# A change to a kernel

A Trainium2 kernel in raw Bass. Each change is traced through the code before it is run; then its result is given, and at the end why.

## The inputs

From the reference program:

~~~python
D_MODEL = 1024
BATCH = 1
SEQ = 256
DEPTH = 2
CHUNK = 64
Q_BLOCK = 128
N_A_LAYERS = DEPTH // 2
N_B_LAYERS = DEPTH - N_A_LAYERS
SSM_GROUP = 16
SSM_GROUPS = D_MODEL // SSM_GROUP
SSM_STATE = 64
DT_MIN = 0.001
DT_MAX = 0.1
N_HEADS = 16
QK_NOPE_DIM = 64
QK_ROPE_DIM = 32
V_HEAD_DIM = 64
Q_LORA_RANK = 256
KV_LORA_RANK = 256
ROPE_THETA = 10000.0
ATTN_SCALE = 1.0 / math.sqrt(QK_NOPE_DIM + QK_ROPE_DIM)
D_FF = ((8 * D_MODEL + 3 * 256 - 1) // (3 * 256)) * 256
EPS = 1e-6
HEAD_DIM = 64
MEM_LEN = 256
MEM_HEADS = 4
MEM_W = MEM_HEADS * HEAD_DIM
MIX_W = D_MODEL
BR_W = MIX_W - MEM_W
A_HEADS = BR_W // HEAD_DIM
B_HEADS = BR_W // (2 * HEAD_DIM)
LORA_W = 64
LORA_A = 64
N_A = DEPTH // 2
N_B = DEPTH - N_A
A_SHIFT = 3 * BR_W + LORA_W + LORA_A
A_IN = A_SHIFT + BR_W + 2 * MEM_W
B_IN = 2 * BR_W + 2 * MEM_W
NORM_EPS = 1e-6
LNX_EPS = 64e-5
_drawn_inputs = setup_inputs
def setup_inputs(seed=0):
    out = dict(first_inputs(seed))
    for name, value in second_inputs(seed + 1).items():
        if name != "x":
            out[name + "_2"] = value
    return out
def setup_inputs(seed=0):
    import zlib
    import numpy as np
    out = dict(_drawn_inputs(seed))
    spreads = {}
    factors = {'norm1_g': 7.839,
     'norm2_g': 2.709,
     's5_lam_re': 200.0,
     's5_b_glu': 8.0,
     'kv_ada_b': 3.423,
     'kv_norm_g': 8.0,
     'kv_a_norm_g': 8.0,
     'k_nope_norm_g': 8.0,
     'k_rope_norm_g': 8.0,
     'mla_q_norm_g': 8.0,
     'mla_q_nope_norm_g': 8.0,
     'mla_q_rope_norm_g': 8.0,
     'mem_norm_2': 8.0,
     'a_lnx_b_2': 22.008,
     'b_lam_k1_2': 25.53,
     'post_norm_2': 2.799,
     'a_w2_2': 8.0,
     'a_a0_2': 8.0,
     'a_a2_2': 3.308,
     'a_k_k_2': 8.0,
     'a_k_a_2': 8.0,
     'a_r_k_2': 2.908,
     'a_lnx_w_2': 8.0,
     'kv_norm_2': 8.0,
     'b_lam_q2_2': 2.921,
     'b_lam_k2_2': 32.109,
     'b_subln_2': 22.161}
    for name, (base, spread) in spreads.items():
        noise = np.random.default_rng([zlib.crc32(name.encode()), seed]).standard_normal(out[name].shape)
        drawn = base * np.exp(spread * noise) if base else spread * noise
        out[name] = __import__('jax').numpy.asarray(drawn.astype(out[name].dtype))
    for name, factor in factors.items():
        out[name] = (out[name] * factor).astype(out[name].dtype)
    return out
~~~

## The kernel

This version passes the check below. Parts that the changes do not touch are left out, as marked.

~~~python
from contextlib import ExitStack
import math
import numpy as np
import concourse.bass as bass
from concourse import mybir
F32 = mybir.dt.float32
I32 = mybir.dt.int32
ALU = mybir.AluOpType
ACT = mybir.ActivationFunctionType
AX_X = mybir.AxisListType.X
P = 128
T = 256
D = 1024
KC = D // P
# ... lines 15 to 21 left out
BJ = 8
# ... lines 23 to 30 left out
MW = 256
# ... lines 32 to 45 left out
PANEL = 2048
ARING = 2
EARLY = 20
WIDE = 20
HALF = 1024
# ... lines 51 to 68 left out
def shape_constants():
# ... lines 70 to 100 left out
    for l in range(6):
        b = 1 << l
        hi, lo = t[None, :], row[:, None]
# ... lines 104 to 114 left out
    at, cols = {}, 0
    for n, a in parts.items():
        at[n] = (cols, a.shape[1])
        cols += a.shape[1]
    return at, np.concatenate([np.asarray(a, np.float32) for a in parts.values()], axis=1)
CONST_AT, CONSTANTS = shape_constants()
# ... lines 121 to 134 left out
    at, counts = {}, []
# ... lines 136 to 142 left out
def blocks_kernel(nc, a, constants, out):
    ctx = ExitStack()
    with ctx:
# ... lines 146 to 154 left out
        hT = sb("hT", KC * T)
        sq = sb("sq", KC * T)
        stat = sb("stat", 4 * T)
        ring = sb("ring", RING * PANEL)
        aring = sb("aring", ARING * PANEL)
        acc = sb("acc", PANEL)
        arena = sb("arena", ARENA)
# ... lines 162 to 165 left out
        def done(name):
            if name not in sems:
                sems[name] = ctx.enter_context(nc.semaphore(name))
            return sems[name]
# ... lines 170 to 187 left out
            def signals(self, name):
                made[name] = made.get(name, 0) + 1
                self.last = (done(name), made[name])
                return done(name), 1
# ... lines 192 to 204 left out
        def filled_at(key):
            b, n = use[key]
            return filled[b], n
# ... lines 208 to 214 left out
        def carve(base, n):
            return arena[:, base:base + n]
# ... lines 217 to 220 left out
        VEC_AT, VEC_N = vector_rows()
        VEC_LOADS = [sum(x[0] == i for x in VEC_AT.values()) for i in range(3)]
        def col(name, j):
            i, r, _ = VEC_AT[name]
            return vec[:, i * P + r + j:i * P + r + j + 1]
        def cols(name, j, k):
            i, r, _ = VEC_AT[name]
# ... lines 228 to 232 left out
        ADA_BLOCKS = [(0, 0, PANEL), (0, PANEL, PANEL), (0, 2 * PANEL, HALF), (0, 2 * PANEL + HALF, HALF),
# ... lines 234 to 287 left out
        row_late = rows[:, :]
# ... lines 289 to 299 left out
        def ada_slot(i):
            if i < WIDE:
                return ADA_SLOTS[i], ADA_SLOTS[:i + 1].count(ADA_SLOTS[i])
            slot = i % ARING
            earlier = ADA_SLOTS.count(slot)
            return slot, earlier + (i - WIDE) // ARING + 1
        def ada_here(i):
# ... lines 307 to 313 stand in the diff
            return bank_of(("ada", blk))[:, 0:ada_width(blk)].rearrange("p (x y n) -> p y x n", y=4, n=32)[:, :, :, 0]
        def ada_place(blk):
            layer, at, n = ADA_BLOCKS[blk]
            at = 96 if layer == "kv" else 48 * layer + at // P
            return at, n // P
        def ada_taken(i):
            blk, ks = ADA_PANELS[i]
            if i >= EARLY:
                return done("ada_used"), i - EARLY + 1
# ... lines 323 to 332 left out
        NGU = FF // P
        NDN = NGU // 2
        hid = carve(ARENA - FF // P * T, FF // P * T).rearrange("p (n t) -> p n t", t=T)
        m1 = Carver(2 * (2 * T + 2 * MW))
# ... lines 337 to 347 left out
        h_sums = halves(KC * T).rearrange("p (x k t) -> p x k t", x=4, t=P)
        first_sum, third_sum = [[halves(T).rearrange("p (m t) -> p m t", t=P) for _ in range(2)] for _ in range(2)]
        up_rows = [halves(2 * T).rearrange("p (m t) -> p m t", t=T) for _ in range(2)]
        latent = [m1(2 * T).rearrange("p (k t) -> p k t", t=T) for _ in range(2)]
        latent_tok = [m1(2 * RKV).rearrange("p (b n) -> p b n", n=RKV) for _ in range(2)]
        krope_tok = m1(2 * DR).rearrange("p (b n) -> p b n", n=DR)
        k_tok1, q_tok1 = [m1(2 * H1 * DQK).rearrange("p (b h n) -> p b h n", b=2, n=DQK) for _ in range(2)]
        v1 = m1(2 * D).rearrange("p (b n) -> p b n", n=D)
        HEADS_AT = m1.o
        qh = m1(H1 * T).rearrange("p (h t) -> p h t", t=T)
        kh = m1(H1 * T).rearrange("p (h t) -> p h t", t=T)
# ... lines 359 to 366 stand in the diff
        pos_f = m1(2)
        turned = m1(2 * H1 * DR).rearrange("p (m h n) -> p m h n", m=2, n=DR)
        latent_ss = m1(3 * 6).rearrange("p (m n) -> p m n", n=6)
        head_ss = m1(3 * 96).rearrange("p (m b n) -> p m b n", b=2, n=48)
        pslots = m1(SLOTS * T).rearrange("p (i t) -> p i t", t=T)
        tslots = m1(6 * T).rearrange("p (i t) -> p i t", t=T)
        soft = m1(3 * 32).rearrange("p (m u) -> p m u", u=32)
        e2 = Carver()
        mem_nat = aring[:, 0:2 * D].rearrange("p (b d) -> p b d", d=D)
# ... lines 376 to 444 left out
        PLAN, at = [], 0
# ... lines 446 to 469 left out
        UPDATES = [None, ("dn", 0), ("wo1",), ("dn", 1)]
        HEAD_LAG = 2
# ... lines 472 to 475 left out
        def in_columns(name, w, n_cols, order=None):
            rows_ = w.rearrange("(k p) n -> p k n", p=P)
# ... lines 478 to 486 stand in the diff
        def swiglu_halves(l):
            wg, wu = [a[x][l].rearrange("(k p) n -> p k n", p=P) for x in ("ffn_w_gate", "ffn_w_up")]
            wd = a["ffn_w_down"][l].rearrange("(k p) n -> p k n", p=P)
            for j in range(NDN):
                gate_up_at[l, j] = len(weights)
                for w in (wg, wu):
                    weights.append((w[:, :, j * 256:(j + 1) * 256], (KC, 256), ("p7", l, j) if j else ("gu", l, 1)))
            for i in range(KC // 2):
                for q in range(DOWN_PANELS):
# ... lines 496 to 540 left out
        place, turn, before = [], [], []
        for i, (_, _, key) in enumerate(weights):
# ... lines 543 to 550 left out
        def slot(i):
            shape = weights[i][1]
            return places[place[i]][:, 0:shape[0] * shape[1]].rearrange("p (k n) -> p k n", n=shape[1])
        def landed_at(i):
            return panel_landed[place[i]], 16 * turn[i]
        def silu_base(l):
            return sum(NDN + 1 if x in HALVED else NGU for x in range(l))
        def copy_of(l, j):
# ... lines 559 to 568 stand in the diff
        def unit_sums(j):
            return sums[:, (j - 1) % 2 * 3 * HALF:((j - 1) % 2 + 1) * 3 * HALF].rearrange("p (x k n) -> p x k n", x=3, n=256)
        def down_sums(d):
            n = 3 * HALF // 2
# ... lines 573 to 580 stand in the diff
        for blk, ks in ADA_PANELS:
            layer, at, n = ADA_BLOCKS[blk]
            ada_source.append(ada_w[layer][:, ks[0]:ks[-1] + 1, at:at + n])
        block = ctx.enter_context(nc.Block())
        @block.tensor
        def _(eng):
# ... lines 587 to 632 left out
            def ada_panels(first, n):
                for i in range(first, first + n):
                    blk, ks = ADA_PANELS[i]
                    m = ada_width(blk)
                    slot, _ = ada_slot(i)
# ... lines 638 to 648 left out
            def row_columns(blk, row, pool):
                eng.wait_ge(*emptied_at(("row", blk)))
                eng.wait_ge(*next_bank(("ada", blk), pool))
                ps = bank_of(("ada", blk)).rearrange("p (x n) -> p x n", n=P)
                for x in range(ada_width(blk) // P):
                    last = eng.transpose(ps[:, x, :], row[:, x * P:(x + 1) * P], ident)
                last.then_inc(*fills(("ada", blk)))
            def ada_rows(blk, pool="a"):
                eng.wait_ge(*ada_taken(ADA_LAST[blk]))
                eng.wait_ge(*next_bank(("row", blk), pool))
                ps = bank_of(("row", blk))
                m = ada_width(blk)
                for x in range(4):
                    last = mm(ps[32 * x:32 * x + 32, 0:m], ones[:, 0:32], ada_sum(blk)[:, x * m:(x + 1) * m])
                last.then_inc(*fills(("row", blk)))
# ... lines 664 to 850 left out
            def mean_of_sum(key, pool="a"):
                eng.wait_ge(*next_bank(key, pool))
                eng.wait_ge(done("square_sums"), SUMS.index(key) + 1)
# ... lines 854 to 863 left out
            def spread_rstd(key):
                eng.wait_ge(done("rstd_columns"), COLUMN_NORMS.index(key) + 1)
# ... lines 866 to 884 left out
            def first_chunks(l, h_base, g, u):
# ... lines 886 to 902 left out
                for i, w in enumerate((g, u)):
                    for k in range(KC):
                        if i == 0:
# ... lines 906 to 912 stand in the diff
                eng.wait_ge(*landed)
                first_chunks(l, h_base, g, u)
# ... lines 915 to 922 left out
                lo, hi = slice(0, KC // 2), slice(KC // 2, KC)
                t1, t2, t3, t4 = [h_sums[:, x] for x in range(4)]
                for j in range(1, NDN):
                    g, landed = panel()
# ... lines 927 to 962 stand in the diff
                        eng.wait_ge(*landed)
# ... lines 964 to 979 stand in the diff
                        if q == DOWN_PANELS - 1:
                            last.then_inc(*fills(dp))
                        multiply(py, 0, w[:, :, 1, 0:P], hp[:, :, 1, 0:P])
                        multiply(py, 1, s4, hp[:, :, 1, P:T])
                        last = multiply(py, 2, w[:, :, 1, P:2 * P], t4)
                        last.then_inc(*(fills(dn) if q == DOWN_PANELS - 1 else pe.signals("down_panel")))
            def swiglu(l, h_base, extra):
                dn_free = [next_bank(("dn", l, i), "b") for i in range(4)]
                dn = [bank_of(("dn", l, i)).rearrange("p (m t) -> p m t", t=T) for i in range(4)]
                def down(j):
                    w, landed = panel()
                    eng.wait_ge(*landed)
                    for kk in range(2):
# ... lines 993 to 996 left out
                        for c in range(KC):
# ... lines 998 to 1000 left out
                            if j == NDN - 1 and kk == 1 and c % 2:
                                last.then_inc(*fills(("dn", l, c // 2)))
# ... lines 1003 to 1023 left out
            def attend(at, steps):
# ... lines 1025 to 1049 left out
                for u in steps:
                    what, p = MEMORY_STEPS[u]
                    if what == "scores":
                        scores(p)
                    elif what == "turn":
# ... lines 1055 to 1066 stand in the diff
                ps = bank_of(("memT", i)).rearrange("p (k b t) -> p k b t", k=2, b=2)
                for k in range(2):
# ... lines 1069 to 1170 left out
            for t in range(H1 + HEAD_LAG + 1):
# ... lines 1172 to 1184 left out
                if t > HEAD_LAG + 1 and t % 2 == 0:
                    pair = (t - HEAD_LAG - 2) // 2
# ... lines 1187 to 1262 left out
            for l in range(1, 6):
# ... lines 1264 to 1288 left out
                for g in range(NU // 8):
                    eng.wait_ge(*emptied_at(("lt", l, g)))
                    beside = ("lx", l, g) if l < 5 else ("b_tok", g)
# ... lines 1292 to 1583 left out
        def _(sp):
# ... lines 1585 to 1617 left out
            def load(i):
                if before[i] is not None:
                    key = weights[before[i]][2]
                    if key[0] == "half":
                        pair, q = divmod(key[2], DOWN_PANELS)
# ... lines 1623 to 1654 left out
        def _(eng):
            v = Program("vector")
            V = nc.vector
            def tt(dst, x, y, op):
                return V.tensor_tensor(dst, x, y, op)
# ... lines 1660 to 1664 left out
            def ada_panel():
# ... lines 1666 to 1669 left out
                slot, turn_ = ada_slot(i)
# ... lines 1671 to 1684 left out
            def ada_bias(blk):
                to, n = ada_place(blk)
                name, at = ("ada_b", to) if to < 96 else ("kv_ada_b", 0)
                dst, bias = ada[:, to:to + n], cols(name, at, n)
                if blk <= ADA_PANELS[EARLY - 1][0]:
                    eng.wait_ge(*emptied_at(("ada", blk)))
                    tt(dst, dst, bias, ALU.add).then_inc(*v.step())
                else:
                    eng.wait_ge(*filled_at(("ada", blk)))
                    x = n // 4
                    tt(dst.rearrange("p (y x) -> p y x", x=x), ada_picked(blk), bias.rearrange("p (y x) -> p y x", x=x),
                       ALU.add).then_inc(*v.empties(("ada", blk)))
# ... lines 1697 to 1811 left out
            def input_powers(b, parts=(0, 1)):
# ... lines 1813 to 1816 left out
                js, k8 = slice(b * BJ, (b + 1) * BJ), slice(0, L5)
# ... lines 1818 to 1825 left out
            def output_powers(b):
                js = slice(b * BJ, (b + 1) * BJ)
# ... lines 1828 to 1874 left out
            for c in range(1, C5 - 1):
                stepped = v.last
                u = c - 1
                js = slice(BJ + 2 * (u // 6), BJ + 2 * (u // 6) + 2)
# ... lines 1879 to 1886 left out
                if u < 6 * BJ // 2:
                    if u % 3 < 2:
                        pw, co = (x, y)[u % 3]
                        tt(q[u % 3], pw[:, k9, js].rearrange("p k j -> p j k").unsqueeze(3).to_broadcast([P, 2, L5, P5]),
                           co[:, js, :].unsqueeze(2).to_broadcast([P, 2, L5, P5]), ALU.mult).then_inc(*v.step())
# ... lines 1892 to 1935 left out
            def combine_tokens(l, h_base):
                eng.wait_ge(done("h_ready"), h_base + KC)
                b11, b12, b21, b22 = [hT3[:, k:k + KC // 2, t:t + P] for k in (0, KC // 2) for t in (0, P)]
                t1, t2, t3, t4 = [h_sums[:, x] for x in range(4)]
                tt(t1, b12, b11, ALU.subtract).then_inc(*v.signals("tokens_combined"))
                one = v.last
                tt(t3, b22, b12, ALU.subtract).then_inc(*v.signals("tokens_combined"))
                eng.wait_ge(*one)
                tt(t2, b22, t1, ALU.subtract).then_inc(*v.signals("tokens_combined"))
                eng.wait_ge(*v.last)
# ... lines 1946 to 1952 stand in the diff
                    eng.wait_ge(*landed_at(at + 1))
# ... lines 1954 to 1965 stand in the diff
                w = slot(down_at[l, d]).rearrange("p (j r) n -> p j r n", r=2)
                a11, a12, a21, a22 = [w[:, :, r, m:m + P] for m in (0, P) for r in range(2)]
                s1, s2, s4 = [down_sums(d)[:, x, 0:n] for x in range(3)]
                eng.wait_ge(*landed_at(down_at[l, d]))
                if d >= 4:
                    i, q = divmod(d - 4, DOWN_PANELS)
                    if q < DOWN_PANELS - 1:
                        eng.wait_ge(done("down_panel"), panels_used(l, d - 4))
                    else:
                        eng.wait_ge(*filled_at(("dn", l, i)))
                tt(s1, a21, a22, ALU.add).then_inc(*v.signals("weights_combined"))
                one = v.last
                tt(a21, a11, a21, ALU.subtract).then_inc(*v.signals("weights_combined"))
                eng.wait_ge(*one)
                tt(s2, s1, a11, ALU.subtract).then_inc(*v.signals("weights_combined"))
# ... lines 1981 to 1990 stand in the diff
                tt(b12, b22, b12, ALU.subtract).then_inc(*v.signals("tokens_combined"))
                eng.wait_ge(*one)
                tt(t2, b22, t1, ALU.subtract).then_inc(*v.signals("tokens_combined"))
                eng.wait_ge(*v.last)
                tt(t4, b21, t2, ALU.subtract).then_inc(*v.signals("tokens_combined"))
            def first_chunks(l, between):
# ... lines 1997 to 2009 left out
                eng.wait_ge(*filled_at(("gu", l, 1)))
# ... lines 2011 to 2025 stand in the diff
                for j in range(1, NDN):
                    nth, two = nth_of(l, j), slice(2 * j, 2 * j + 2)
                    p1, p6, p7, p5 = [(x, l, j) for x in ("p1", "p6", "p7", "p5")]
# ... lines 2029 to 2031 left out
                    if j < NDN - 1:
                        combine_weights(l, j + 1, 2)
                    eng.wait_ge(done("first_copied"), copy_of(l, j))
# ... lines 2035 to 2041 stand in the diff
                    eng.wait_ge(*two_ready)
                    eng.wait_ge(done("half_products"), 3 * nth + 2)
                    tt(u3, ps(p7), u2, ALU.add).then_inc(*v.signals("halves_read"))
# ... lines 2045 to 2056 stand in the diff
                        combine_weights(l, j + 2, 1)
                    eng.wait_ge(*filled_at(p7))
                    tt(up[:, :, half_0], ps(p7), u2, ALU.add).then_inc(*v.empties(p7))
                    eng.wait_ge(*v.last)
                    eng.wait_ge(*emptied_at(p1))
# ... lines 2062 to 2068 stand in the diff
                    u2, u3 = first_sum[i % 2], third_sum[i % 2]
                    out0, out1 = up_rows[i % 2][:, 0, :], up_rows[i % 2][:, 1, :]
                    eng.wait_ge(done("first_copied"), copy_of(l, NDN + i))
# ... lines 2072 to 2079 left out
                    eng.wait_ge(*filled_at(dn))
# ... lines 2081 to 2083 left out
                    tt(out0[:, half_1], py[:, 1], u3[:, 1], ALU.add).then_inc(*v.empties(dn))
                    for c, x in ((2 * i, out0), (2 * i + 1, out1)):
                        eng.wait_ge(*v.last)
                        stt(xT3[:, c, :], x, ada_cols(l, 5)[:, c:c + 1], xT3[:, c, :], ALU.mult, ALU.add)\
# ... lines 2088 to 2100 stand in the diff
                extra(1)
                for c in range(2, NGU):
                    eng.wait_ge(*filled_at(("gu", l, c)))
                    ps = bank_of(("gu", l, c))
                    eng.wait_ge(done("silu_ready"), silu_base(l) + c + 1)
                    tt(hid[:, c, :], hid[:, c, :], ps[:, T:2 * T], ALU.mult).then_inc(*v.empties(("gu", l, c)))
                    extra(c)
                for c in range(KC):
                    eng.wait_ge(*filled_at(("dn", l, c // 2)))
                    ps = bank_of(("dn", l, c // 2)).rearrange("p (m t) -> p m t", t=T)
                    stt(xT3[:, c, :], ps[:, c % 2, :], ada_cols(l, 5)[:, c:c + 1], xT3[:, c, :], ALU.mult, ALU.add)\
                        .then_inc(*(v.empties(("dn", l, c // 2)) if c % 2 else v.step()))
# ... lines 2113 to 2136 left out
                        eng.wait_ge(*filled_at(key))
                        V.tensor_copy(at.dst(p), bank_of(key)[:, 0:P]).then_inc(*v.empties(key))
# ... lines 2139 to 2150 stand in the diff
            gq = modulation(2, 1, 1, cols("norm1_g", KC, KC))
            latent_gain = inverse_columns(("ms", 2))
# ... lines 2153 to 2164 left out
            for part in (PI2_A, PI2_B, PI2_C):
                eng.wait_ge(*v.last)
                stt(ang[0], ang[1], -part, ang[0], ALU.mult, ALU.add).then_inc(*v.step())
# ... lines 2168 to 2192 left out
            def turn(x, n, b, tells=None):
# ... lines 2194 to 2199 left out
                tt(x4[:, :, 0, :], t[1][:, :, 0, :], t[0][:, :, 1, :], ALU.subtract).then_inc(*v.step())
# ... lines 2201 to 2260 left out
            for t in range(H1 + HEAD_LAG + 1):
# ... lines 2262 to 2275 left out
                if t > HEAD_LAG and (t - HEAD_LAG - 1) % 2:
                    pair = (t - HEAD_LAG - 1) // 2
# ... lines 2278 to 2391 left out
            for l in range(1, 6):
                for g in range(NU // 8):
                    us = slice(8 * g, 8 * g + 8)
                    pair = [(key, x) for key, x in (("lx", x7), ("ly", y7)) if not (key == "lx" and l == 5)]
                    for key, _ in pair:
                        eng.wait_ge(*filled_at((key, l, g)))
                    for key, x in pair:
                        b, _ = use[(key, l, g)]
# ... lines 2400 to 2574 left out
        def _(eng):
# ... lines 2576 to 2635 left out
            def take_row(blk, row):
                eng.wait_ge(*filled_at(("row", blk)))
                m = ada_width(blk)
                act(row[:, 0:m], bank_of(("row", blk))[:, 0:m], ACT.Copy).then_inc(*s.empties(("row", blk)))
# ... lines 2640 to 2707 left out
            for i in range(4):
# ... lines 2709 to 2718 left out
                act(sq[:, i * 2 * T:(i + 1) * 2 * T], xT[:, i * 2 * T:(i + 1) * 2 * T], ACT.Square)\
                    .then_inc(*s.signals("squares"))
            def squares(r, ahead=lambda pair: None):
                for pair in range(4):
                    ahead(pair)
                    if r >= len(UPDATES):
                        eng.wait_ge(done("post_added"), KC * (r - len(UPDATES)) + 2 * (pair + 1))
                    else:
                        key = UPDATES[r]
                        if key[0] == "dn" and key[1] in HALVED:
                            eng.wait_ge(done("down_added"), KC * HALVED.index(key[1]) + 2 * pair + 2)
                        else:
                            eng.wait_ge(*emptied_at((*key, pair)))
                    if r == 2:
                        act(raw_h[:, 2 * pair, 0:T], xT3[:, 2 * pair, :], ACT.Identity,
                            scale=gains[:, 2 * pair:2 * pair + 1]).then_inc(*s.signals("raw_ready0"))
                    if r == 3:
                        act(raw_a[:, 2 * pair, :], xT3[:, 2 * pair, :], ACT.Identity,
                            scale=cols("pre_norm_2", 0, KC)[:, 2 * pair:2 * pair + 1]).then_inc(*s.signals("raw_ready0"))
                    act(sq[:, pair * 2 * T:(pair + 1) * 2 * T], xT[:, pair * 2 * T:(pair + 1) * 2 * T], ACT.Square)\
                        .then_inc(*s.signals("squares"))
# ... lines 2740 to 2747 left out
            def shift(dst, layer, which, base):
                for k in range(KC):
# ... lines 2750 to 2756 stand in the diff
                eng.wait_ge(*filled_at(("gu", l, 1)))
                act(hid[:, 1, :], bank_of(("gu", l, 1))[:, 0:T], ACT.Silu).then_inc(*s.signals("silu_ready"))
                for j in range(1, NDN):
                    nth, two = nth_of(l, j), slice(2 * j, 2 * j + 2)
                    p1, p5 = ("p1", l, j), ("p5", l, j)
                    ps = bank_of(p1)[:, 0:T].rearrange("p (m t) -> p m t", t=P)
                    eng.wait_ge(done("half_products"), 3 * nth + 1)
                    act(first_sum[j % 2], ps, ACT.Copy).then_inc(*s.signals("first_copied"))
                    eng.wait_ge(*filled_at(p1))
# ... lines 2766 to 2771 stand in the diff
                act(first_sum[i % 2][:, 0, :], bank_of(key)[:, 0:P], ACT.Copy).then_inc(*s.signals("first_copied"))
            def swiglu(l, extra=lambda c: None):
                eng.wait_ge(*emptied_at(("gate0", l)))
                act(hid[:, 0, :], hid[:, 0, :], ACT.Silu, bias=gains[:, 7 * KC:7 * KC + 1])\
                    .then_inc(*s.signals("silu_ready"))
                extra(0)
                for c in range(1, NGU):
                    eng.wait_ge(*filled_at(("gu", l, c)))
                    ps = bank_of(("gu", l, c))
                    act(hid[:, c, :], ps[:, 0:T], ACT.Silu).then_inc(*s.signals("silu_ready"))
                    extra(c)
            def attend(at, steps, panels=()):
                for u in steps:
# ... lines 2785 to 2793 left out
                    if what == "scores":
                        if p >= 3:
                            eng.wait_ge(*filled_at(("pt", at.name, p - 3)))
                        for r in range(2):
                            key, x = ("s", at.name, p, r), 2 * p + r
                            eng.wait_ge(done("max_" + at.name), x + 1)
                            act(at.probs[:, p % 3, r, :], bank_of(key)[:, 0:T], ACT.Exp, bias=soft2[:, 0, x:x + 1],
# ... lines 2801 to 2813 stand in the diff
            take_memory(2)
            take_memory(3)
            shift(hT3, "kv", 0, KC)
            take_row(7, row_late)
# ... lines 2818 to 2820 left out
            for pair in range(4):
                two = slice(2 * pair, 2 * pair + 2)
# ... lines 2823 to 3106 left out
        def _(eng):
            g = Program("gpsimd")
            def ada_load(i):
                slot, turn_ = ada_slot(i)
                if slot >= ARING + RING:
                    eng.wait_ge(*filled_at((("w", 3, 1, 1), ("bu", 1), ("bu", 2), ("kern", 1))[slot - ARING - RING]))
                if turn_ > 1:
                    eng.wait_ge(*ada_taken(max(x for x in range(i) if ada_slot(x)[0] == slot)))
                n = ADA_BLOCKS[ADA_PANELS[i][0]][2]
                eng.dma_start(early_slots[slot].rearrange("p (k n) -> p k n", n=n), ada_source[i])\
                   .then_inc(ada_landed[slot], 16)
            G = nc.gpsimd
            G.memset(c_half, 0.0).then_inc(*g.signals("halves_clear"))
            for t in range(3, L5 - 1):
                G.memset(toep[0:P - P5 * (t + 1), t, :], 0.0).then_inc(*g.signals("toeplitz_clear"))
# ... lines 3122 to 3128 stand in the diff
            eng.wait_ge(*emptied_at(("dn", 0, 3)))
# ... lines 3130 to 3132 left out
            for m, names in enumerate((("k_nope_norm_g", "k_rope_norm_g"), ("mla_q_nope_norm_g", "mla_q_rope_norm_g"))):
                for name, lo, hi in zip(names, (0, DN), (DN, DQK)):
                    x = a[name] if m == 0 else a[name][0]
                    eng.dma_start(gain_rows[:, m, lo:hi], x.partition_broadcast(P)).then_inc(done("gain_rows_landed"), 16)
# ... lines 3137 to 3140 left out
            eng.wait_ge(*emptied_at(("dn", 1, 3)))
# ... lines 3142 to 3146 left out
            for dst in (x7, y7):
                if dst is y7:
                    eng.wait_ge(done("grown_used"), 1)
                G.tensor_copy(dst, eye.unsqueeze(1).to_broadcast([P, NU, CR])).then_inc(*g.signals("eyes_ready"))
            for l in range(2, 6):
# ... lines 3152 to 3155 left out
                at, _ = CONST_AT["levels_t"]
# ... lines 3157 to 3176 left out
~~~

## The check

Each version is built for the chip and then run in the instruction-level simulator with its race detector on. The run must end, and the outputs must be finite and agree with the reference within bounds. A version can fail by a data race, a semaphore race, a deadlock, NaN or inf, wrong values, a read of memory that it has not written, or a refusal by the build. The simulator fills memory that was never written with NaN and refuses most reads of bytes that still belong to an earlier tile.

## Change 1, to the kernel above

~~~diff
--- before.py
+++ after.py
@@ -307,7 +307,7 @@
             slot, turn_ = ada_slot(i)
             return ada_landed[slot], 16 * turn_
         def ada_sum(blk):
-            return (sq if blk in (4, 6) else acc)[:, 0:ADA_BLOCKS[blk][2]]
+            return (sq if blk == 4 else hT if blk == 6 else acc)[:, 0:ADA_BLOCKS[blk][2]]
         def ada_width(blk):
             return ADA_BLOCKS[blk][2] // 4
         def ada_picked(blk):
@@ -359,8 +359,9 @@
         k_sq = kh[:, :, :].rearrange("p h t -> p (h t)")[:, 0:2 * H1 * DN].rearrange("p (b h n) -> p b h n", b=2, n=DN)
         q_sq = qh[:, :, :].rearrange("p h t -> p (h t)")[:, 0:2 * H1 * DQK].rearrange("p (b h n) -> p b h n", b=2, n=DQK)
         o1 = m1(KC * T).rearrange("p (k t) -> p k t", t=T)
-        hid_sums = [acc[:, 0:12 * P], carve(m1.o - KC * T, 12 * P), aring[:, KC * T:KC * T + 9 * P]]
-        hid_sums = [x.rearrange("p (x j t) -> p x j t", x=3, t=P) for x in hid_sums]
+        hid_sums = [[x, carve(m1.o - KC * T, 12 * P), h_sums.rearrange("p x k t -> p (x k t)")[:, 0:9 * P]]
+                    for x in (carve(0, 12 * P), acc[:, 0:12 * P])]
+        hid_sums = [[x.rearrange("p (x j t) -> p x j t", x=3, t=P) for x in y] for y in hid_sums]
         gain_rows = m1(2 * DQK).rearrange("p (m n) -> p m n", n=DQK)
         angle = m1(4 * DR).rearrange("p (m b n) -> p m b n", b=2, n=DR // 2)
         pos_i = m1(2)
@@ -478,9 +479,8 @@
             for i in order or range((n_cols + 255) // 256):
                 m = min(256, n_cols - 256 * i)
                 weights.append((rows_[:, :, 256 * i:256 * i + m], (rows_.shape[1], m), (*name, i)))
-        HALVED = (1,)
+        HALVED = (0, 1)
         DOWN_PANELS = 3
-        UNITS = NDN - 1 + DOWN_PANELS * KC // 2
         gate_up_at, down_at = {}, {}
         def down_pairs(q):
             return range(4 * q, min(4 * q + 4, NDN))
@@ -559,10 +559,16 @@
             return (NDN - 1 + KC // 2) * HALVED.index(l) + j
         def nth_of(l, j):
             return (NDN - 1) * HALVED.index(l) + j - 1
-        def unit_of(l, j):
-            return UNITS * HALVED.index(l) + j - 1
-        def down_unit(l, d):
-            return UNITS * HALVED.index(l) + NDN - 1 + d
+        def summed(l, j, part):
+            if l:
+                return done("weights_combined"), 2 * (NDN - 1) + 4 * (j - 1) + part
+            if part < 3:
+                return done("weights_combined"), 2 * (j - 1) + part
+            return done("weights_beside"), 2 * (j - 1) + part - 2
+        def down_summed(l, d):
+            if l:
+                return done("weights_combined"), 6 * (NDN - 1) + 4 * (d + 1)
+            return done("weights_beside"), 2 * (NDN - 1) + 4 * (d + 1)
         def panels_used(l, d):
             n, (i, q) = DOWN_PANELS - 1, divmod(d, DOWN_PANELS)
             return n * (KC // 2 * HALVED.index(l) + i) + q + 1
@@ -573,8 +579,8 @@
             return sums[:, d % 4 * n:(d % 4 + 1) * n].rearrange("p (x k n) -> p x k n", x=3, n=P)
         def hid_pair(js):
             return hid[:, 2 * js[0]:2 * js[-1] + 2, :].rearrange("p (j r) t -> p j r t", r=2)
-        def hid_sum(x, js):
-            return hid_sums[js[0] // 4][:, x, js[0] % 4:js[-1] % 4 + 1, :]
+        def hid_sum(l, x, js):
+            return hid_sums[l][js[0] // 4][:, x, js[0] % 4:js[-1] % 4 + 1, :]
         ada_w = {l: a["ada_w"][l].rearrange("(k p) n -> p k n", p=P) for l in range(2)}
         ada_w["kv"] = a["kv_ada_w"].rearrange("(k p) n -> p k n", p=P)
         ada_source = []
@@ -906,7 +912,7 @@
                             eng.wait_ge(done("h_ready"), h_base + k + 1)
                         last = mm(ps[:, i, :], w[:, k, P:2 * P], hT3[:, k, :], k == 0, k == KC - 1)
                 last.then_inc(*fills(("gu", l, 1)))
-            def swiglu_of_halves(l, h_base):
+            def swiglu_of_halves(l, h_base, beside=lambda j: None, beside_down=lambda i, q: None):
                 g, landed = panel()
                 eng.wait_ge(*landed)
                 u, landed = panel()
@@ -927,36 +933,38 @@
                     eng.wait_ge(*landed)
                     u, landed = panel()
                     eng.wait_ge(*landed)
-                    n, nth, pool = unit_of(l, j), nth_of(l, j), "ab"[j % 2]
+                    nth, pool = nth_of(l, j), "ab"[j % 2]
                     s1, s2, s4 = [unit_sums(j)[:, x] for x in range(3)]
                     p1, p6, p7, p5 = [(x, l, j) for x in ("p1", "p6", "p7", "p5")]
                     eng.wait_ge(*next_bank(p1, pool))
                     multiply(p1, g[:, lo], hT3[:, lo, 0:P]).then_inc(*pe.signals("half_products"))
-                    eng.wait_ge(done("weights_combined"), 4 * n + 2)
+                    eng.wait_ge(*summed(l, j, 2))
                     if j == 1:
-                        eng.wait_ge(done("tokens_combined"), 28 * HALVED.index(l) + 3)
+                        eng.wait_ge(done("tokens_combined"), 24 * HALVED.index(l) + 3)
                     eng.wait_ge(*next_bank(p6, pool))
                     multiply(p6, s2, t2).then_inc(*fills(p6))
-                    eng.wait_ge(done("weights_combined"), 4 * n + 3)
+                    eng.wait_ge(*summed(l, j, 3))
                     eng.wait_ge(*next_bank(p7, pool))
                     multiply(p7, u[:, lo], t3).then_inc(*pe.signals("half_products"))
                     eng.wait_ge(*next_bank(p5, pool))
                     multiply(p5, s1, t1).then_inc(*pe.signals("half_products"))
                     eng.wait_ge(done("first_copied"), copy_of(l, j))
                     multiply(p1, g[:, hi], hT3[:, hi, 0:P], False).then_inc(*fills(p1))
-                    eng.wait_ge(done("weights_combined"), 4 * n + 4)
+                    eng.wait_ge(*summed(l, j, 4))
                     eng.wait_ge(done("halves_read"), 2 * nth + 2)
                     multiply(p5, s4, hT3[:, hi, P:T], False).then_inc(*fills(p5))
                     if j == 1:
-                        eng.wait_ge(done("tokens_combined"), 28 * HALVED.index(l) + 4)
+                        eng.wait_ge(done("tokens_combined"), 24 * HALVED.index(l) + 4)
                     eng.wait_ge(done("halves_read"), 2 * nth + 1)
                     multiply(p7, u[:, hi], t4, False).then_inc(*fills(p7))
+                    beside(j)
                 for i in range(KC // 2):
                     dp, dn = ("dp", l, i), ("dn", l, i)
                     eng.wait_ge(*next_bank(dp))
                     eng.wait_ge(*next_bank(dn, "b"))
                     px, py = [bank_of(x).rearrange("p (x t) -> p x t", t=P) for x in (dp, dn)]
                     for q in range(DOWN_PANELS):
+                        beside_down(i, q)
                         js = down_pairs(q)
                         d = DOWN_PANELS * i + q
                         w, landed = panel()
@@ -964,16 +972,16 @@
                         w = w.rearrange("p (j r) n -> p j r n", r=2)
                         hp = hid_pair(js)
                         s1, s2, s4 = [down_sums(d)[:, x] for x in range(3)]
-                        t1, t2, t4 = [hid_sum(x, js) for x in range(3)]
+                        t1, t2, t4 = [hid_sum(l, x, js) for x in range(3)]
                         def multiply(to, at, w, x):
                             for jj in range(len(js)):
                                 last = eng.matmul(to[:, at, :], w[:, jj], x[:, jj], start=q == 0 and jj == 0 and at == 0,
                                                   stop=q == DOWN_PANELS - 1 and jj == len(js) - 1, skip_group_check=True)
                             return last
                         if i == 0:
-                            eng.wait_ge(done("tokens_combined"), 28 * HALVED.index(l) + 4 + 8 * (q + 1))
+                            eng.wait_ge(done("tokens_combined"), 24 * HALVED.index(l) + 4 + (8, 16, 20)[q])
                         multiply(px, 0, w[:, :, 0, 0:P], hp[:, :, 0, 0:P])
-                        eng.wait_ge(done("weights_combined"), 4 * down_unit(l, d) + 4)
+                        eng.wait_ge(*down_summed(l, d))
                         multiply(px, 1, s2, t2)
                         multiply(px, 2, w[:, :, 0, P:2 * P], hp[:, :, 0, P:T])
                         last = multiply(px, 3, s1, t1)
@@ -1055,12 +1063,22 @@
                         transposes(p)
                     else:
                         values(p)
+            ROWS_AT, COLUMNS_AT = {3: 3, 7: 4}, {4: 3, 8: 4}
             def ada_beside(j):
-                if j in (2, 4, 6, 8):
-                    ada_rows(2 + j // 2)
-                if j in (3, 5, 7, 9):
-                    row_columns(2 + j // 2, row_late, "a")
-            swiglu(0, 0, ada_beside)
+                if j in ROWS_AT:
+                    ada_rows(ROWS_AT[j])
+                if j in COLUMNS_AT:
+                    row_columns(COLUMNS_AT[j], row_late, "a")
+            def ada_beside_down(i, q):
+                if (i, q) == (0, 0):
+                    ada_rows(5)
+                if (i, q) == (0, 2):
+                    row_columns(5, row_late, "a")
+                if (i, q) == (2, 1):
+                    ada_rows(6)
+                if (i, q) == (3, 0):
+                    row_columns(6, row_late, "a")
+            swiglu_of_halves(0, 0, ada_beside, ada_beside_down)
             eng.wait_ge(done("mem_landed"), 16)
             def memory_columns(i):
                 eng.wait_ge(*next_bank(("memT", i)))
@@ -1946,7 +1964,7 @@
                 tt(t4, b21, t2, ALU.subtract).then_inc(*v.signals("tokens_combined"))
             def combine_weights(l, j, part):
                 lo, hi = slice(0, KC // 2), slice(KC // 2, KC)
-                at, n = gate_up_at[l, j], unit_of(l, j)
+                at = gate_up_at[l, j]
                 g, u = slot(at), slot(at + 1)
                 s1, s2, s4 = [unit_sums(j)[:, x] for x in range(3)]
                 if part == 1:
@@ -1954,12 +1972,12 @@
                     tt(s1, u[:, lo], u[:, hi], ALU.add).then_inc(*v.signals("weights_combined"))
                 elif part == 2:
                     eng.wait_ge(*landed_at(at))
-                    eng.wait_ge(done("weights_combined"), 4 * n + 1)
+                    eng.wait_ge(*summed(l, j, 1))
                     tt(s2, s1, g[:, lo], ALU.subtract).then_inc(*v.signals("weights_combined"))
                 elif part == 3:
                     tt(u[:, lo], g[:, lo], u[:, lo], ALU.subtract).then_inc(*v.signals("weights_combined"))
                 else:
-                    eng.wait_ge(done("weights_combined"), 4 * n + 2)
+                    eng.wait_ge(*summed(l, j, 2))
                     tt(s4, g[:, hi], s2, ALU.subtract).then_inc(*v.signals("weights_combined"))
             def combine_down(l, d):
                 n = len(down_pairs(d % DOWN_PANELS))
@@ -1981,10 +1999,10 @@
                 eng.wait_ge(*v.last)
                 tt(s4, a12, s2, ALU.subtract).then_inc(*v.signals("weights_combined"))
             hid_done = [None]
-            def combine_hidden(js):
+            def combine_hidden(l, js):
                 h = hid_pair(js)
                 b11, b12, b21, b22 = [h[:, :, r, t:t + P] for r in range(2) for t in (0, P)]
-                t1, t2, t4 = [hid_sum(x, js) for x in range(3)]
+                t1, t2, t4 = [hid_sum(l, x, js) for x in range(3)]
                 eng.wait_ge(*hid_done[0])
                 tt(t1, b12, b11, ALU.subtract).then_inc(*v.signals("tokens_combined"))
                 one = v.last
@@ -2011,15 +2029,16 @@
                 eng.wait_ge(done("silu_ready"), silu_base(l) + 2)
                 tt(hid[:, 1, :], hid[:, 1, :], bank_of(("gu", l, 1))[:, T:2 * T], ALU.mult)\
                     .then_inc(*v.empties(("gu", l, 1)))
-            def swiglu_of_halves(l, h_base, behind):
+            def swiglu_of_halves(l, h_base, behind, beside=lambda j: None, beside_down=lambda i: None):
                 def between(c):
                     if c == 0:
                         combine_weights(l, 1, 1)
                         combine_weights(l, 1, 2)
                     else:
                         combine_tokens(l, h_base)
-                        combine_weights(l, 1, 3)
-                        combine_weights(l, 1, 4)
+                        if l:
+                            combine_weights(l, 1, 3)
+                            combine_weights(l, 1, 4)
                         combine_weights(l, 2, 1)
                 first_chunks(l, between)
                 half_0, half_1 = slice(0, P), slice(P, T)
@@ -2035,7 +2054,9 @@
                     eng.wait_ge(*filled_at(p6))
                     tt(u2, ps(p6), u2, ALU.add).then_inc(*v.empties(p6))
                     two_ready = v.last
-                    if j < NDN - 1:
+                    if l == 0:
+                        pass
+                    elif j < NDN - 1:
                         combine_weights(l, j + 1, 3)
                     else:
                         combine_down(l, 0)
@@ -2045,12 +2066,15 @@
                     eng.wait_ge(*v.last)
                     eng.wait_ge(done("half_products"), 3 * nth + 3)
                     tt(up[:, :, half_1], ps(p5), u3, ALU.add).then_inc(*v.signals("halves_read"))
-                    if j < NDN - 1:
+                    beside(j)
+                    if l == 0:
+                        pass
+                    elif j < NDN - 1:
                         combine_weights(l, j + 1, 4)
                     else:
                         combine_down(l, 1)
-                    if j % 2 == 0:
-                        combine_hidden([j - 2, j - 1])
+                    if j % 2 == 0 and j < NDN - 1:
+                        combine_hidden(l, [j - 2, j - 1])
                     eng.wait_ge(*filled_at(p5))
                     tt(hid[:, two, half_1], ps(p5), u2, ALU.add).then_inc(*v.empties(p5))
                     if j < NDN - 2:
@@ -2062,7 +2086,8 @@
                     eng.wait_ge(done("silu_ready"), silu_base(l) + 2 + j)
                     tt(hid[:, two, :], hid[:, two, :], up, ALU.mult).then_inc(*v.step())
                     hid_done[0] = v.last
-                combine_hidden([NDN - 1])
+                    beside(j)
+                combine_hidden(l, [8, 9, 10])
                 def down_outputs(i):
                     dp, dn = ("dp", l, i), ("dn", l, i)
                     px, py = [bank_of(x).rearrange("p (x t) -> p x t", t=P) for x in (dp, dn)]
@@ -2088,13 +2113,12 @@
                             .then_inc(*v.signals("down_added"))
                     eng.wait_ge(*v.last)
                     behind(i)
-                combine_down(l, 2)
-                combine_down(l, 3)
-                ahead = 4
+                ahead = 2
                 for i in range(KC // 2):
-                    for d in range(ahead, min(3 * i + 6, DOWN_PANELS * KC // 2)):
+                    for d in range(ahead, min(3 * i + 6, DOWN_PANELS * KC // 2)) if l else ():
                         combine_down(l, d)
                     ahead = 3 * i + 6
+                    beside_down(i)
                     down_outputs(i)
             def swiglu(l, extra):
                 first_chunks(l, lambda c: extra(0) if c else None)
@@ -2139,12 +2163,18 @@
             V.tensor_copy(rstd, inverse_columns(("ms", 1))).then_inc(*v.empties(("ms", 1)))
             eng.wait_ge(*v.last)
             scale_chunks(hT3, gains, "h_scaled")
-            def ada_beside(c):
-                for _ in range(2 if c < 14 else 1):
+            def ada_beside(j):
+                ada_panel()
+                if j in (4, 8):
+                    ada_bias({4: 3, 8: 4}[j])
+            def ada_beside_down(i):
+                if i == 0:
+                    ada_bias(5)
+                if i == 3:
+                    ada_bias(6)
+                for _ in range(4):
                     ada_panel()
-                if c in (7, 11, 15, 19):
-                    ada_bias({7: 3, 11: 4, 15: 5, 19: 6}[c])
-            swiglu(0, ada_beside)
+            swiglu_of_halves(0, 0, lambda i: None, ada_beside, ada_beside_down)
             sum_squares("squares", 4, (1,), last=1)
             eng.wait_ge(*v.last)
             gk = modulation(1, "kv", 1, cols("kv_norm_g", 0, KC))
@@ -2750,7 +2780,7 @@
                     eng.wait_ge(done("h_scaled"), base + k + 1)
                     act(dst[:, k, :], dst[:, k, :], ACT.Identity, bias=ada_cols(layer, which)[:, k:k + 1])\
                         .then_inc(*s.signals("h_ready"))
-            def swiglu_of_halves(l):
+            def swiglu_of_halves(l, beside=lambda j: None):
                 eng.wait_ge(*emptied_at(("gate0", l)))
                 act(hid[:, 0, :], hid[:, 0, :], ACT.Silu, bias=gains[:, 7 * KC:7 * KC + 1])\
                     .then_inc(*s.signals("silu_ready"))
@@ -2766,6 +2796,7 @@
                     act(hid[:, two, 0:P], ps, ACT.Silu).then_inc(*s.empties(p1))
                     eng.wait_ge(*emptied_at(p5))
                     act(hid[:, two, P:T], hid[:, two, P:T], ACT.Silu).then_inc(*s.signals("silu_ready"))
+                    beside(j)
             def copy_down(l, i):
                 key = ("dp", l, i)
                 eng.wait_ge(*filled_at(key))
@@ -2801,13 +2832,17 @@
                                 accum_out=soft2[:, 1, x:x + 1]).then_inc(*s.empties(key))
             root_columns(("ms", 1))
             shift(hT3, 0, 3, 0)
-            swiglu(0, lambda c: take_row({5: 3, 9: 4, 13: 5, 17: 6}[c], row_late) if c in (5, 9, 13, 17) else None)
+            swiglu_of_halves(0, lambda j: take_row({3: 3, 7: 4}[j], row_late) if j in (3, 7) else None)
             def take_memory(i):
                 eng.wait_ge(*filled_at(("memT", i)))
                 act(memT[:, 2 * i:2 * i + 2, :].rearrange("p k t -> p (k t)"), bank_of(("memT", i)), ACT.Copy)\
                     .then_inc(*s.empties(("memT", i)))
             act(gains[:, 3 * KC:3 * KC + 1], eps_column, ACT.Sqrt).then_inc(*s.step())
-            squares(1)
+            def beside_down(pair):
+                if pair in (0, 2):
+                    take_row(5 if pair == 0 else 6, row_late)
+                copy_down(0, pair)
+            squares(1, beside_down)
             take_memory(0)
             take_memory(1)
             root_columns(("ms", 2))
@@ -3122,7 +3157,57 @@
             eng.wait_ge(done("b_landed"), 16 * 2)
             for i in range(EARLY):
                 ada_load(i)
-            for i in range(EARLY, len(ada_source)):
+            for i in range(EARLY, EARLY + ARING):
+                ada_load(i)
+            def tt(dst, x, y, op):
+                return G.tensor_tensor(dst, x, y, op)
+            def combine_beside(j):
+                lo, hi = slice(0, KC // 2), slice(KC // 2, KC)
+                at = gate_up_at[0, j]
+                gw, uw = slot(at), slot(at + 1)
+                _, s2, s4 = [unit_sums(j)[:, x] for x in range(3)]
+                eng.wait_ge(*landed_at(at))
+                eng.wait_ge(*summed(0, j, 1))
+                tt(uw[:, lo], gw[:, lo], uw[:, lo], ALU.subtract).then_inc(*g.signals("weights_beside"))
+                if j > 2:
+                    eng.wait_ge(*filled_at(("p5", 0, j - 2)))
+                eng.wait_ge(*summed(0, j, 2))
+                tt(s4, gw[:, hi], s2, ALU.subtract).then_inc(*g.signals("weights_beside"))
+            def combine_down(d):
+                n = len(down_pairs(d % DOWN_PANELS))
+                w = slot(down_at[0, d]).rearrange("p (j r) n -> p j r n", r=2)
+                a11, a12, a21, a22 = [w[:, :, r, m:m + P] for m in (0, P) for r in range(2)]
+                s1, s2, s4 = [down_sums(d)[:, x, 0:n] for x in range(3)]
+                eng.wait_ge(*landed_at(down_at[0, d]))
+                if d < 4:
+                    eng.wait_ge(*filled_at(("p5", 0, NDN - 2 + d // 2)))
+                else:
+                    i, q = divmod(d - 4, DOWN_PANELS)
+                    if q < DOWN_PANELS - 1:
+                        eng.wait_ge(done("down_panel"), panels_used(0, d - 4))
+                    else:
+                        eng.wait_ge(*filled_at(("dn", 0, i)))
+                tt(s1, a21, a22, ALU.add).then_inc(*g.signals("weights_beside"))
+                one = g.last
+                tt(a21, a11, a21, ALU.subtract).then_inc(*g.signals("weights_beside"))
+                eng.wait_ge(*one)
+                tt(s2, s1, a11, ALU.subtract).then_inc(*g.signals("weights_beside"))
+                eng.wait_ge(*g.last)
+                tt(s4, a12, s2, ALU.subtract).then_inc(*g.signals("weights_beside"))
+            ahead = EARLY + ARING
+            combine_beside(1)
+            for j in range(1, NDN):
+                if j < NDN - 1:
+                    combine_beside(j + 1)
+                for i in range(ahead, ahead + 2):
+                    ada_load(i)
+                ahead += 2
+            for d in range(DOWN_PANELS * KC // 2):
+                combine_down(d)
+                for i in range(ahead, min(ahead + (2 if d % 3 == 1 else 1), len(ada_source))) if d > 1 else ():
+                    ada_load(i)
+                    ahead = i + 1
+            for i in range(ahead, len(ada_source)):
                 ada_load(i)
             eng.wait_ge(done("ada_used"), len(ada_source) - EARLY)
             eng.dma_start(mem_nat, a["mem_2"][0].rearrange("(b p) d -> p b d", p=P)).then_inc(done("mem_landed"), 16)
~~~

### Trace

1. Hunks in order.
 - `ada_sum`: block 6 moves from `sq` to `hT`.
 - `hid_sums` becomes per layer: arena 0 or `acc`, the `o1` place, and part of `h_sums`.
 - `HALVED = (0, 1)`, so layer 0 takes the halved product.
 - `summed` and `down_summed` split the weight sums between `weights_combined` (Vector) and `weights_beside` (GpSimd).
 - PE: new waits, token counts 24 per layer, and `beside` and `beside_down` hooks for ada rows and columns.
 - Vector: `combine_hidden` regrouped, parts 3 and 4 dropped for layer 0, ada panels and biases moved into hooks.
 - Scalar: `take_row` at units 3 and 7, then at pairs 0 and 2 of `squares`.
 - GpSimd: `combine_beside` and `combine_down`, mixed with `ada_load`.

2. Sizes. D_FF = 2816, so NGU = 22 and NDN = 11, with units j = 1..10 and 12 down panels. EARLY = 20 fits blocks 0, 1 and 2 (8+8+4 panels). The old hook took 14*2 + 8 = 36 panels, so 56 in all: block 3 is 20..23, block 4 is 24..31, block 5 is 32..39, block 6 is 40..47, block 7 is 48..55. The new code takes two per unit (20) and four per down pair (16), again 36. The panel count agrees.

3. `weights_combined`. Layer 0 Vector order is part 1 and part 2 of unit 1, part 1 of unit 2, then per unit part 2 of j+1 and part 1 of j+2. That is 2(j-1)+part, 20 in all. Layer 1 starts at 20 = `2 * (NDN - 1)`, and its down sums start at 20+40 = 60 = `6 * (NDN - 1)`. `weights_beside` gives 2 per unit and then 4 per down panel, matching `down_summed`. These counts are right.

4. `tokens_combined`. `combine_tokens` gives 4. `combine_hidden` runs at j = 2, 4, 6, 8 and once for [8, 9, 10], 4 signals each, 20. Per layer 24, and `(8, 16, 20)[q]` matches the pairs 0..3, 4..7 and 8..10 of `down_pairs(q)`. The third `hid_sums` (9P = 1152 columns) overlies t1, t2 and the start of t3 of `h_sums`. It is written after Vector has waited on p6, p7 and p5 of unit 10, the last readers. That closes it.

5. Does GpSimd deadlock? After `combine_beside(2)`, loads 22 and 23 wait for panels 20 and 21, which Vector takes in the middle and at the end of unit 1; unit 1 needs only `combine_beside(1)`. At j = 10, loads 40 and 41 wait for panels 38 and 39, taken in unit 10. In the down phase load 42 follows d = 2 and waits for panel 40, taken after `ada_bias(5)`; PE fills that at (0, 2), needing only d = 0 and 1. Load 47 follows d = 6, which waits for `dn` 0, already reachable. Load 55 comes last. No cycle shows.

6. Sum buffers on GpSimd. `s4` of unit j waits for p5 of j-2. Down panels 0 and 1 use the first half of `sums` (unit 9), panels 2 and 3 the second (unit 10), and `NDN - 2 + d // 2` gives 9, 9, 10, 10. All operands are SBUF, so the rule in the Trainium skill's PSUM page that GpSimd cannot touch PSUM is kept. What earlier occupied arena columns 0..1535 and `sums` is on lines left out.

7. Vector hook. In the loop, `beside(j)` stands after the `halves_read` signal of p5, and `beside(j)` stands again after `hid_done[0] = v.last`. The function passed is:
 `ada_panel()` then `if j in (4, 8): ada_bias({4: 3, 8: 4}[j])`.
 Unit 4, middle: panel 26, then `ada_bias(3)`. Unit 4, end: panel 27, then `ada_bias(3)` again. Unit 8 does the same with block 4. Does anything stop the second call? No state is kept in the printed hook or in `ada_bias`.

8. What does the second call do? Block 3 exceeds `ADA_PANELS[EARLY - 1][0]` = 2, so the else branch runs: it waits on `filled_at(("ada", 3))`, already met, then adds from PSUM with `.then_inc(*v.empties(("ada", blk)))`. The value written to `ada` is the same if the bank is unchanged. The bank's emptied semaphore, however, rises twice for one use. The body of `empties` is left out. `filled_at` returns `filled[b], n` from `use[key]`, and elsewhere each bank use is emptied once (for example `v.empties(...) if c % 2 else v.step()`), so the count serves as the number of uses emptied.

9. Does the first call deadlock instead? PE fills ada 3 in `beside(4)`, after unit 4's products. These need `halves_read`, already signalled, GpSimd's part 4, and Scalar's copies. Row 3 was emptied by Scalar in unit 3. Vector gets through, so both calls are reached.

10. Follow the count. Let ada 3 be use n of its bank; after unit 4 emptied stands at n+1. Use n+1 of that bank then counts as emptied before it is filled. The pool layout is left out; with four banks taken in turn, the order row 3, p1, p6, p7, p5 of unit 4, ada 3, then p1, p6, p7, p5 of unit 6 puts p5 of unit 6 on ada 3's bank. Scalar waits `eng.wait_ge(*emptied_at(p5))` before `act(hid[:, two, P:T], hid[:, two, P:T], ACT.Silu)`. That wait is already met, so Silu reads and writes `hid` while Vector's `tt(hid[:, two, half_1], ps(p5), u2, ALU.add)` has no order with it. If p1 were the next use, Vector's `emptied_at(p1)` would pass early before it multiplies `hid`; if another, PE's later `next_bank` would pass one use early.

11. Is the second PSUM read itself ordered? PE may take the bank after the first increment. For p5 of unit 6 PE first waits `summed(0, 6, 2)`, which Vector signals in unit 5, after the second bias. In that layout the read is ordered, so the harm is the surplus count.

12. Remaining places. `acc` is rewritten by block 5 from unit 7, after ada 3 was filled, so the row product has read it. Block 6 in `hT` begins at panel 40, after unit 10's products. `take_row(6)` waits for row 6, which PE issues after transposing row 5. These hold.

13. Forecast. The repeated `ada_bias` under the doubled `beside(j)` is present on every schedule, and the surplus emptied count releases a later wait one use early. It should be met as an unordered pair of accesses, most likely on `hid` or a PSUM bank around unit 6. Stale values would follow, but the race detector should speak first. A semaphore race report, or a check inside the unseen `empties`, is the smaller alternative.

Verdict before the run: it fails with a data race (chance of passing: 7 in 100).

### Result

The version failed with a data race.

~~~text
RaceCondition: Single-core race (core 0)
WRITE(arena) without proper synchronization with prior op WRITE(arena) which is Activation instruction #132, but this WRITE is only synchronized with Activation instructions through #130.
Prior Instruction I-9401 : ACT Activation wait:S[bank1_emptied]>=17 out=[dt.float32@arena_set+27736:[[30168, 128], [256, 2], [1, 128]]] in=[dt.float32@arena_set+27736:[[30168, 128], [256, 2], [1, 128]], 0, 1, 0] func=ActivationFunctionType.Silu  update:S[silu_ready]++1
Current Instruction I-7434 : DVE TensorTensor wait:S[bank1_filled]>=17 out=[dt.float32@arena_set+27736:[[30168, 128], [256, 2], [1, 128]]] in=[dt.float32@psum_set+512:[[4096, 128], [1, 256]], dt.float32@arena_set+12296:[[30168, 128], [1, 256]]] op=AluOpType.add  update:S[bank1_emptied]++1
~~~

## Trying a fix

Steps 7, 8 and 10 found this fault: Silu's `bank1_emptied>=17` is met early by the repeated `ada_bias(3)`, so it races with Vector's add from PSUM column 512, bank 1, on `hid`. Each bias needs one call; only the hook's two calls need telling apart, for blocks 3 and 4.

~~~diff
--- before.py
+++ after.py
@@ -2030,5 +2030,5 @@
                 tt(hid[:, 1, :], hid[:, 1, :], bank_of(("gu", l, 1))[:, T:2 * T], ALU.mult)\
                     .then_inc(*v.empties(("gu", l, 1)))
-            def swiglu_of_halves(l, h_base, behind, beside=lambda j: None, beside_down=lambda i: None):
+            def swiglu_of_halves(l, h_base, behind, beside=lambda j, end: None, beside_down=lambda i: None):
                 def between(c):
                     if c == 0:
@@ -2067,5 +2067,5 @@
                     eng.wait_ge(done("half_products"), 3 * nth + 3)
                     tt(up[:, :, half_1], ps(p5), u3, ALU.add).then_inc(*v.signals("halves_read"))
-                    beside(j)
+                    beside(j, False)
                     if l == 0:
                         pass
@@ -2087,5 +2087,5 @@
                     tt(hid[:, two, :], hid[:, two, :], up, ALU.mult).then_inc(*v.step())
                     hid_done[0] = v.last
-                    beside(j)
+                    beside(j, True)
                 combine_hidden(l, [8, 9, 10])
                 def down_outputs(i):
@@ -2164,7 +2164,7 @@
             eng.wait_ge(*v.last)
             scale_chunks(hT3, gains, "h_scaled")
-            def ada_beside(j):
+            def ada_beside(j, end):
                 ada_panel()
-                if j in (4, 8):
+                if end and j in (4, 8):
                     ada_bias({4: 3, 8: 4}[j])
             def ada_beside_down(i):
~~~

Each use of an ada bank is now emptied once, so Silu in unit 6 waits for the add again, and block 4 is mended alike. Both hook calls still take a panel, so 20 panels remain. The bias at the end of units 4 and 8 waits only for PE work already released and precedes block 5's first write to `acc`. The down phase, not reached in a clean run, may hold a second fault. Chance of passing: 68 in 100.

The patched version passed the check.

The run confirms the cure: the race is gone and no second fault showed in the down phase. No chip ran the patched version. The forecast's "precedes block 5's first write to `acc`" holds only for the bias in unit 4: block 5 starts with panel 32 in unit 7, before the bias in unit 8. That does no harm, since block 4 is summed in `sq`. No part of the change is given up.

## Why change 1 failed

The rule comes from the code: one increment of the emptied count per bank use. Before the change the hook ran once for each chunk `c`, so its test of `c` gave one bias per block. A chip counts the same increments, so Silu could run on `hid` before the add and its result be overwritten without Silu: harm, though not run.

The trace in hindsight. Steps 7, 8 and 10 decided it. Step 10 rested on a guess, "with four banks taken in turn", since the pool layout is left out; the message fits it. With the arena's row step of 30168, `hid` (22 chunks of 256 columns) begins at 24536, so 27736 is column 128 of chunk 12, the second half of unit 6, and Silu's wait and the add's increment are on one bank. That ada 3 used bank 1 is not printed. Step 8 inferred one emptying per use from the printed calls, since the body of `empties` is left out; the message and the run of the patched version support that. The patched version keeps the GpSimd order of step 5 and the overlays of steps 4, 6 and 12 unchanged, and it passed with them. Step 13's forecast of an unordered pair on `hid` in unit 6 was met; its alternative of a semaphore race was not what was reported.

To carry over. When a change calls one hook from two places in a loop body, run the hook at both places for the indices it tests and count the semaphore increments: a second emptying of one bank use can release the next use's wait early.
